# Two gated feed-forward layers around a convolution, pooling and state-space mixer

A Trainium2 kernel in Tile, and a series of changes to it. Each change is traced through the code, then its result is given.

The kernel runs one trunk step on a residual `h` of 1024 features by 520 columns: a first feed-forward layer, a mixer, a second feed-forward layer and a final norm. `mm3` takes operands split into a high and a low part and accumulates three matmuls per product in PSUM. Each feed-forward layer takes its 22 blocks of width 128 in chunks of 8, 8 and 6; `plain_out` and `step` build the gates and `down` or `down_by_half` adds the chunk's result to `h`. During the second layer the generator `new_states` also updates sixteen recurrent-state blocks and writes them to `nss`. Tile sets the semaphores, hands out the slots of each tag and may reorder ready work, while `tc.keep_in_program_order` pins chosen instructions.

## The inputs

The reference program's inputs, by name, type and shape:

~~~text
x_prompt: float32 [1, 512, 1024]
x_sample: float32 [8, 1, 1024]
state_pool: float32 [1, 8, 15, 512]
state_conv: float32 [1, 8, 3, 1536]
state_ssm: float32 [1, 8, 16, 64, 128]
ffn1_norm: float32 [1, 1024]
ffn1_w_gate: float32 [1, 1024, 2816]
ffn1_w_up: float32 [1, 1024, 2816]
ffn1_w_down: float32 [1, 2816, 1024]
mix_norm: float32 [1, 1024]
w_in: float32 [1, 1024, 3088]
w_pool: float32 [1, 4, 128, 128]
pool_scale: float32 [1, 512]
conv_w: float32 [1, 4, 1536]
conv_b: float32 [1, 1536]
dt_bias: float32 [1, 16]
a_log: float32 [1, 16]
d_skip: float32 [1, 16]
ssd_norm: float32 [1, 1024]
w_out: float32 [1, 1536, 1024]
ffn2_norm: float32 [1, 1024]
ffn2_w_gate: float32 [1, 1024, 2816]
ffn2_w_up: float32 [1, 1024, 2816]
ffn2_w_down: float32 [1, 2816, 1024]
final_norm: float32 [1024]
~~~

## The kernel

This version passes the check below. Parts that the changes do not touch are left out, as marked.

~~~python
from contextlib import ExitStack, nullcontext
import numpy as np
import concourse.bass as bass
import concourse.tile as tile
from concourse import mybir
from concourse._compat import with_exitstack
F32 = mybir.dt.float32
F32R = mybir.dt.float32r
AF = mybir.ActivationFunctionType
ALU = mybir.AluOpType
PSUM = bass.MemoryType.PSUM
DRAM = bass.MemoryType.DRAM
P = 128
D = 1024
SEQ = 512
NS = 8
NT = SEQ + NS
HB = NT // 2
HALVES = (slice(0, HB), slice(HB, NT))
KD = D // P
FFN = 2816
KF = FFN // P
EPS = 1e-6
NH = 16
CH = 128
NC = SEQ // CH
WINDOWS = (2, 4, 8, 16)
PAST = 15
NX = 8
CHUNKS = (8, 8, 6)
NG = 9
ON_ACT = 4
CONV_PLAN = (
# ... lines 34 to 36 left out
GATE_PLAN = (
# ... lines 38 to 40 left out
LAST_PLAN = "h0 h2 h1 n0 h3 n1 n2 n3"
SAMPLE_U = 3 + SEQ
LU = SAMPLE_U + 4 * NS
SAMPLE_P = PAST + SEQ
LP = SAMPLE_P + 16 * NS
VEC = {}
# ... lines 47 to 51 left out
NVEC = _o
@with_exitstack
def tile_trunk_step(ctx: ExitStack, tc: tile.TileContext, ins: dict, outs: dict):
    nc = tc.nc
    def pool(name, side, **kw):
        return tc.alloc_tile_pool(name=name, bufs=1, side=side, reuse_waits="tile", **kw)
    cst = ctx.enter_context(tc.tile_pool(name="cst", bufs=1, side="left"))
    act = ctx.enter_context(tc.tile_pool(name="act", bufs=1, side="left"))
    wp = ctx.enter_context(tc.tile_pool(name="wp", bufs=3, side="right"))
    tmp = ctx.enter_context(tc.tile_pool(name="tmp", bufs=3, side="right"))
    dr = ctx.enter_context(tc.tile_pool(name="dr", bufs=1, space=DRAM))
    ps = [None]
    def bank(name):
        return ps[0].tile([P, 512], F32, tag="ps", name=name)
    vx = act.tile([P, NVEC + KD * NT], F32, tag="h", name="h")
    vec = vx[:, :NVEC]
    h = vx[:, NVEC:].rearrange("p (d t) -> p d t", d=KD)
    def v(name, i, n=P):
        return vec[:n, VEC[name] + i : VEC[name] + i + 1]
    ones = cst.tile([P, P], F32, tag="ones", name="ones")
    nc.vector.memset(ones, 1.0)
    eps = cst.tile([P, 1], F32, tag="eps", name="eps")
    nc.vector.memset(eps, EPS)
    def raw_pair(name):
        return wp.tile([P, 2, 1024], F32, tag="raw", bufs=2, name=f"raw_{name}")
    half = []
    def raw_tile(name):
        if not half:
            t = raw_pair(name)
            half.extend([t[:, 1], t[:, 0]])
        return half.pop()
    def split(src, n, name, hp, nb, tags):
        hi, lo = (hp.tile([P, 1024], F32R, tag=t, bufs=nb, name=f"{t}_{name}")[:, :n] for t in tags)
        h, l = hi, lo
        if len(src.shape) == 3:
            h, l = (t.rearrange("p (j c) -> p j c", j=src.shape[1]) for t in (hi, lo))
        nc.scalar.copy(h, src)
        nc.vector.tensor_tensor(out=l, in0=src, in1=h.bitcast(F32), op=ALU.subtract)
        return hi, lo
    def load_unit(src, n, name):
        raw = raw_tile(name)[:, :n]
        nc.sync.dma_start(out=raw, in_=src)
        return split(raw, n, name, wp, 3, ("whi", "wlo"))
    def mm3(ps, whi, wlo, xhi, xlo, start, stop, pin=False, **kw):
        first = nc.tensor.matmul(ps, whi, xhi, start=start, stop=False, **kw)
        if pin:
            tc.keep_in_program_order(first)
        nc.tensor.matmul(ps, whi, xlo, start=False, stop=False, **kw)
        nc.tensor.matmul(ps, wlo, xhi, start=False, stop=stop, **kw)
    def ws(w, k, m=P):
        return w[:, k * m : (k + 1) * m]
    def stat(name):
        return (act.tile([P, NT], F32, tag="acc", name=f"acc_{name}"),
                act.tile([P, NT], F32, tag="r", name=f"r_{name}"))
    def new_x(xp, name):
        xh = xp.tile([P, KD, NT], F32R, tag="xa", bufs=2, name=f"xh_{name}")
        xl = xp.tile([P, KD, NT], F32R, tag="xa", bufs=2, name=f"xl_{name}")
        return xh, xl, *stat(name)
    def prep(nx, norm, d, hs, name):
        xh, xl, acc, _ = nx
        g = v(norm, d)
        nc.scalar.activation(out=xh[:, d, hs], in_=h[:, d, hs], func=AF.Copy, scale=g)
        nc.vector.scalar_tensor_tensor(out=xl[:, d, hs], in0=h[:, d, hs], scalar=g, in1=xh[:, d, hs].bitcast(F32),
                                       op0=ALU.mult, op1=ALU.subtract)
        sumsq(acc, d, hs, name)
    def sumsq(acc, d, hs, name):
        n = hs.stop - hs.start
        if d == 0:
            nc.scalar.activation(out=acc[:, hs], in_=h[:, d, hs], func=AF.Square)
        else:
            sq = tmp.tile([P, HB], F32, tag="ta", name=f"sq_{name}_{d}")
            nc.scalar.activation(out=sq[:, :n], in_=h[:, d, hs], func=AF.Square)
            nc.vector.tensor_tensor(out=acc[:, hs], in0=acc[:, hs], in1=sq[:, :n], op=ALU.add)
    def squares(nx, wx, d, name):
        if d == 0:
            nc.scalar.activation(out=nx[2], in_=h[:, d], func=AF.Square)
            return
        sq = wx.tile([P, 2, HB], F32, tag="tg", bufs=2, name=f"sq_{name}_{d}").rearrange("p b t -> p (b t)")
        nc.scalar.activation(out=sq, in_=h[:, d], func=AF.Square)
        nc.vector.tensor_tensor(out=nx[2], in0=nx[2], in1=sq, op=ALU.add)
    def rstd(r, acc, hs, width, name):
        ps = bank(f"psr_{name}")[:, : hs.stop - hs.start]
        for k, sq in enumerate(acc):
            nc.tensor.matmul(ps, ones, sq, start=k == 0, stop=k == len(acc) - 1)
        nc.scalar.activation(out=r[:, hs], in_=ps, func=AF.Sqrt, bias=eps, scale=1.0 / width)
        nc.vector.reciprocal(out=r[:, hs], in_=r[:, hs])
    def rstds(nx, name):
        for b, hs in enumerate(HALVES):
            rstd(nx[3], [nx[2][:, hs]], hs, D, f"{name}{b}")
    def new_xt(xp, name):
        return (xp.tile([P, KD // 2, 7, HB], F32R, tag="xth", name=f"xth_{name}"),
                xp.tile([P, KD // 2, 7, HB], F32R, tag="xtl", name=f"xtl_{name}"), *stat(name))
    def scaled(gp, nb, norm, j, name):
        xg = gp.tile([P, 4, HB], F32, tag="g", bufs=nb, name=f"xg_{name}{j}")
        for d, out in ((j, xg[:, 0::3]), (j + KD // 2, xg[:, 1:3])):
            nc.scalar.activation(out=out, in_=h[:, d].rearrange("p (b t) -> p b t", b=2), func=AF.Copy,
                                 scale=v(norm, d))
        return xg
    def prep_pair(nx, gp, nb, xg, j, name):
        xth, xtl, _, _ = nx
        xd = gp.tile([P, 4, HB], F32, tag="g", bufs=nb, name=f"xd_{name}{j}")
# ... lines 153 to 161 left out
    class Ffn:
        def __init__(self, nx, i, wx, gp, direct):
            self.nx, self.i, self.wx, self.gp, self.direct = nx, i, wx, gp, direct
            self.states = None
            self.w, self.A, self.BE, self.ac, self.g, self.tg, self.raw, self.banks, self.behind = ({} for _ in range(9))
        def plain_load(self, f, j=None):
            if f not in self.raw:
                self.raw[f] = raw_pair(f"{self.i}_{f}")
# ... lines 170 to 177 left out
        def plain(self, f, xg, j, us=(0, 1)):
            for u in us:
                if (f, u) not in self.banks:
                    n = f"P{self.i}_{f}{u}"
                    if f == 1 and u == 0:
                        bs = [ps[0].tile([P, 512], F32, tag="A", bufs=2, name=f"{n}{b}") for b in range(2)]
                    else:
                        t = ps[0].tile([P, 2, 512], F32, tag="BE", bufs=2, name=n)
# ... lines 186 to 191 left out
        def plain_out(self, f):
            tg = self.wx.tile([P, 2, HB], F32, tag="tg", bufs=2, name=f"tg{self.i}_{f}")
            g = self.g[f] = self.gp.tile([P, 2, 2, HB], F32R, tag="g", bufs=NG, name=f"g{self.i}_{f}")
            for b, hs in enumerate(HALVES):
                free = nc.vector.tensor_tensor(out=tg[:, b], in0=self.banks[f, 0][b][:, :HB], in1=self.nx[3][:, hs],
                                               op=ALU.mult)
            nc.scalar.activation(out=tg, in_=tg, func=AF.Silu)
            for b in range(2):
                nc.vector.scalar_tensor_tensor(out=tg[:, b], in0=self.banks[f, 1][b][:, :HB], scalar=-1.0, in1=tg[:, b],
                                               op0=ALU.mult, op1=ALU.mult)
            nc.scalar.copy(g[:, 0], tg)
            nc.vector.tensor_tensor(out=g[:, 1], in0=tg, in1=g[:, 0].bitcast(F32), op=ALU.subtract)
            return free.ins
        def load(self, f):
            i, wx, src = self.i, self.wx, ins[f"w{self.i}gu"]
            n = f"{i}_{f}"
            raw = raw_pair(n)
            nc.sync.dma_start(out=raw[:, 0], in_=src[2 * f])
            nc.sync.dma_start(out=raw[:, 1], in_=src[2 * f + 1])
            d1 = split(raw[:, 0], 1024, f"{n}a", wp, 3, ("whi", "wlo"))
            s1 = wx.tile([P, 2, 512], F32, tag="sw", bufs=2, name=f"s1_{n}")
            s2 = wx.tile([P, 2, 512], F32, tag="sw", bufs=2, name=f"s2_{n}")
            up0 = raw[:, 1, :512].unsqueeze(1).to_broadcast([P, 2, 512])
            diag = bass.AP(up0.tensor, up0.offset - 1024, [up0.ap[0], (1536, 2), up0.ap[2]])
            nc.vector.tensor_tensor(out=s1, in0=diag, in1=up0, op=ALU.add)
            nc.vector.tensor_tensor(out=s2[:, 0], in0=s1[:, 1], in1=raw[:, 0, :512], op=ALU.add)
            nc.vector.tensor_tensor(out=s2[:, 1], in0=s2[:, 0], in1=raw[:, 0, 512:], op=ALU.add)
            e1 = split(s1.rearrange("p q c -> p (q c)"), 1024, f"{n}c", wx, 2, ("shi", "slo"))
            e2 = split(s2.rearrange("p q c -> p (q c)"), 1024, f"{n}d", wx, 2, ("shi", "slo"))
            d2 = split(raw[:, 1, 512:], 512, f"{n}b", wp, 3, ("whi", "wlo"))
            self.w[f] = {1: (d1, 0), 2: (d1, 4), 7: (e1, 0), 5: (e1, 4), 6: (e2, 0), 3: (e2, 4), 4: (d2, 0)}
        def product(self, f, p):
            js = range(KD // 2)
            if f not in self.A:
                with tc.issue_after(self.behind[f]) if f in self.behind else nullcontext():
                    self.load(f)
                n = f"{self.i}_{f}"
                self.A[f] = ps[0].tile([P, 512], F32, tag="A", bufs=2, name=f"A{n}")
                self.BE[f] = ps[0].tile([P, 2, 512], F32, tag="BE", bufs=2, name=f"BE{n}")
                self.ac[f] = [self.wx.tile([P, 2, HB], F32, tag="ac", bufs=3, name=f"ac{n}_{q}") for q in range(2)]
            slot, dst, opens = {1: (0, 0, True), 2: (1, 1, True), 5: (3, 2, True), 6: (5, 0, False),
                                3: (2, 2, False), 7: (4, 0, False), 4: (6, 0, False)}[p]
            out = self.A[f] if dst == 0 else self.BE[f][:, dst - 1]
            (whi, wlo), k0 = self.w[f][p]
            xth, xtl = self.nx[:2]
            for j in js:
                mm3(out[:, :HB], ws(whi, k0 + j), ws(wlo, k0 + j), xth[:, j, slot], xtl[:, j, slot], opens and j == 0,
                    j == KD // 2 - 1, skip_group_check=True)
            a, c = self.ac[f]
            keep = {1: a[:, 0], 6: a[:, 1], 7: c[:, 0], 5: c[:, 1]}.get(p)
            if keep is not None:
                nc.scalar.copy(keep, out[:, :HB])
            if p == 7:
                nc.vector.tensor_tensor(out=c[:, 0], in0=c[:, 0], in1=c[:, 1], op=ALU.add)
        def gates(self, f):
            tg = self.tg[f] = self.wx.tile([P, 2, HB], F32, tag="tg", bufs=2, name=f"tg{self.i}_{f}")
            nc.vector.tensor_tensor(out=tg, in0=self.BE[f][:, :, :HB], in1=self.ac[f][0], op=ALU.add)
            nc.vector.tensor_tensor(out=tg, in0=tg, in1=self.nx[3].rearrange("p (b t) -> p b t", b=2), op=ALU.mult)
            nc.scalar.activation(out=tg, in_=tg, func=AF.Silu)
            nc.vector.tensor_tensor(out=tg[:, 1], in0=self.ac[f][1][:, 0], in1=tg[:, 1], op=ALU.mult)
        def close(self, f):
            tg = self.tg[f]
            nc.vector.tensor_tensor(out=tg[:, 0], in0=self.A[f][:, :HB], in1=tg[:, 0], op=ALU.mult)
            g = self.g[f] = self.gp.tile([P, 2, 2, HB], F32R, tag="g", bufs=NG, name=f"g{self.i}_{f}")
            nc.scalar.copy(g[:, 0], tg)
            nc.vector.tensor_tensor(out=g[:, 1], in0=tg, in1=g[:, 0].bitcast(F32), op=ALU.subtract)
        def scales(self):
            rstds(self.nx, f"f{self.i}")
        def rest(self, before, last_chunk):
            lo = 0
            for c, n in enumerate(CHUNKS):
                hi = lo + n
                last = hi == KF
                for f in range(self.direct if c == 0 else lo + 1, hi if last else hi + 1):
                    self.step(f)
                if last:
                    self.product(KF - 1, 4)
                    with tc.high_priority():
                        self.close(KF - 1)
                    wd = before()
                else:
                    self.product(hi + 1, 1)
                    self.product(hi, 4)
                    self.close(hi)
                if last and wd is not None:
                    self.down_by_half(c, lo, last_chunk, wd)
                else:
                    self.down(c, lo, hi, last_chunk if last else None)
                lo = hi
        def step(self, f):
            if self.states is not None and f > 2:
                next(self.states, None)
            if f not in self.A:
                self.product(f, 1)
            if f - 1 not in self.g and f > self.direct:
                self.product(f - 1, 4)
                self.close(f - 1)
            for p in (2, 5, 6, 3, 7) if f == KF - 1 else (5, 6, 3, 7, 2):
                self.product(f, p)
            self.gates(f)
        def down(self, c, lo, hi, after):
            n = hi - lo
            banks, units = {}, {}
            def part(d, ks):
                if d not in units:
                    units[d] = load_unit(ins[f"w{self.i}d"][d, :, lo * P : hi * P], n * P, f"{self.i}d{d}_{c}")
                    banks[d] = ps[0].tile([P, 2, 512], F32, tag="BE", bufs=2, name=f"dn{self.i}_{d}_{c}")
                wh, wl = units[d]
                for b in range(2):
                    for k in ks:
                        g = self.g[lo + k]
                        mm3(banks[d][:, b, :HB], ws(wh, k), ws(wl, k), g[:, 0, b], g[:, 1, b], k == 0, k == n - 1)
            def done(d):
                t = self.wx.tile([P, 2, HB], F32, tag="tg", bufs=2, name=f"td{self.i}_{d}_{c}")
                hd = h[:, d].rearrange("p (b t) -> p b t", b=2)
                nc.vector.scalar_tensor_tensor(out=t, in0=banks[d][:, :, :HB], scalar=-0.5,
                                               in1=self.nx[3].rearrange("p (b t) -> p b t", b=2), op0=ALU.mult,
                                               op1=ALU.mult)
                if after is None:
                    nc.vector.tensor_tensor(out=hd, in0=t, in1=hd, op=ALU.add)
                    return
                for b, hs in enumerate(HALVES):
                    nc.vector.tensor_tensor(out=h[:, d, hs], in0=t[:, b], in1=h[:, d, hs], op=ALU.add)
                    after(d, b, hs)
            first = 0
            if after is not None:
                part(0, range(n - 1))
                part(1, range(n - 1))
                part(0, range(n - 1, n))
                done(0)
                part(1, range(n - 1, n))
                done(1)
                first = 2
            for d in range(first, KD):
                part(d, range(n))
                done(d)
        def down_by_half(self, c, lo, after, wd):
            n = KF - lo
            banks, units = {}, []
            for d in range(KD):
                src, name = ins[f"w{self.i}d"][d, :, lo * P :], f"{self.i}d{d}_{c}"
                raw = raw_tile(name)[:, : n * P]
                nc.sync.dma_start(out=raw, in_=src)
                if d < 4:
                    home = (wp, 3, ("whi", "wlo")) if d < 2 else (self.wx, 2, ("shi", "slo"))
                    units.append(split(raw, n * P, name, *home))
                    continue
                hi, lw = (wd.tile([P, n * P], F32R, tag=t, bufs=KD - 4, name=f"{t}_{name}") for t in ("dhi", "dlo"))
                nc.scalar.copy(hi, raw)
                nc.vector.tensor_tensor(out=lw, in0=raw, in1=hi.bitcast(F32), op=ALU.subtract)
                units.append((hi, lw))
            def part(d, b, ks):
                if (d, b) not in banks and d % 4 < 2:
                    t = ps[0].tile([P, 2, 512], F32, tag="BE", bufs=2, name=f"dh{self.i}_{d}{b}")
                    banks[d, b], banks[d + 1, b] = t[:, 0], t[:, 1]
                elif (d, b) not in banks:
                    banks[d, b] = ps[0].tile([P, 512], F32, tag="A", bufs=2, name=f"dh{self.i}_{d}{b}")
                wh, wl = units[d]
                for k in ks:
                    g = self.g[lo + k]
                    mm3(banks[d, b][:, :HB], ws(wh, k), ws(wl, k), g[:, 0, b], g[:, 1, b], k == 0, k == n - 1,
                        pin=b == 1 and k == 0)
            def done(d, b):
                hs = HALVES[b]
                t = self.wx.tile([P, 2, HB], F32, tag="tg", bufs=2, name=f"th{self.i}_{d}{b}")[:, 0]
                nc.vector.scalar_tensor_tensor(out=t, in0=banks[d, b][:, :HB], scalar=-0.5, in1=self.nx[3][:, hs],
                                               op0=ALU.mult, op1=ALU.mult)
                nc.vector.tensor_tensor(out=h[:, d, hs], in0=t, in1=h[:, d, hs], op=ALU.add)
                after(d, b, hs)
            for d in range(3):
                part(d, 0, range(n - 1))
            for b in range(2):
                for d in range(KD):
                    part(d, b, range(n - 1, n) if b == 0 and d < 3 else range(n))
                    done(d, b)
    def ffn_psum(name):
        ps[0] = tc.alloc_tile_pool(name=name, bufs=2, space=PSUM, reuse_waits="tile")
# ... lines 369 to 374 left out
    for j in range(KD // 2):
        for d in (j, j + KD // 2):
            q = slice(NVEC + d * NT if d else 0, NVEC + (d + 1) * NT)
            nc.sync.dma_start(out=vx[:, q], in_=ins["x"][:, q])
        ffn1.plain_load(0, j)
        xg1.append(scaled(g1, NG, "ffn1_norm", j, "f1"))
        with tc.high_priority():
            for d in (j, j + KD // 2):
# ... lines 383 to 395 left out
    def before1():
        xt1.release()
        xa.append(pool("xa", "left"))
    def after1(d, b, hs):
        if not nx2:
            nx2.append(new_x(xa[0], "mx"))
        prep(nx2[0], "mix_norm", d, hs, f"mx{d}{b}")
    ffn1.rest(before1, after1)
    g1.release()
    wx1.release()
    ps[0].release()
    f2 = {}
    def open_f2():
        ps[0].release()
        ffn_psum("ppf2")
        f2["wx"], f2["xt"] = pool("wx2", "right"), pool("xt2", "right")
        f2["xg"] = pool("xg2", "right")
        f2["ffn"] = Ffn(new_xt(f2["xt"], "f2"), 2, f2["wx"], None, 1)
    def fin(d, b, hs):
        nx = f2["ffn"].nx
        if b:
            with tc.high_priority():
                squares(nx, f2["wx"], d, "f2")
        j = d - KD // 2
        if j >= 0 and b:
            f2[j] = scaled(f2["xg"], 4, "ffn2_norm", j, "f2")
    def fill(j):
        if not j:
            f2["ffn"].plain_load(0)
        f2["ffn"].plain(0, f2[j], j)
        prep_pair(f2["ffn"].nx, f2["xg"], 4, f2[j], j, "f2")
    ps[0] = tc.alloc_tile_pool(name="ppm", bufs=8, space=PSUM, reuse_waits="tile")
    mixer(tc, ins, outs, dict(locals()))
    f2["xg"].release()
    xa[0].release()
    g2 = f2["ffn"].gp = pool("g2", "left")
    f2["st"] = pool("st2", "left")
    f2["ffn"].states = f2["states"](f2["st"])
    with tc.high_priority():
        f2["ffn"].scales()
        f2["ffn"].behind[2] = f2["ffn"].plain_out(0)
    last = act.tile([P, NT], F32, tag="acc", name="acc_last")
    res = []
    def before2():
        f2["xt"].release()
        f2["hg"] = pool("hg", "right")
        res.append(f2["hg"].tile([P, KD, NT], F32, tag="hg", name="hg"))
        res.append(f2["hg"].tile([P, NT], F32, tag="rl", name="r_last"))
        return f2["hg"]
    todo, late = [], []
    def after2(d, b, hs):
        hg = res[0]
        if (d, b) == (0, 1):
            finish(0, [last[:, HALVES[0]]])
        elif b and todo:
            todo.pop(0)()
        if b and d >= KD - 2:
            late.append(tmp.tile([P, HB], F32, tag="ta", name=f"sq_last{d}"))
            nc.scalar.activation(out=late[-1], in_=h[:, d, hs], func=AF.Square)
        else:
            sumsq(last, d, hs, f"l{d}{b}")
        if (d, b) == (KD - 1, 1):
            nc.vector.tensor_scalar(out=hg[:, d, hs], in0=h[:, d, hs], scalar1=v("final_norm", d), scalar2=None,
                                    op0=ALU.mult)
            finish(1, [last[:, hs], *late])
            while todo:
                todo.pop(0)()
            return
        nc.scalar.activation(out=hg[:, d, hs], in_=h[:, d, hs], func=AF.Copy, scale=v("final_norm", d))
    def finish(b, sqs):
        hs, hg, rl = HALVES[b], *res
        ps = bank(f"psl{b}")
        for k, sq in enumerate(sqs):
            nc.tensor.matmul(ps[:, :HB], ones, sq, start=k == 0, stop=k == len(sqs) - 1)
        cuts = (0, HB // 2, HB)
        quarters = [slice(cuts[i], cuts[i + 1]) for i in range(2)]
        for q in quarters:
            nc.scalar.activation(out=rl[:, hs][:, q], in_=ps[:, q], func=AF.Sqrt, bias=eps, scale=1.0 / D)
        def inverse(q):
            tc.keep_in_program_order(nc.vector.reciprocal(out=rl[:, hs][:, q], in_=rl[:, hs][:, q]))
        def out(d):
            tc.keep_in_program_order(
                nc.vector.tensor_tensor(out=hg[:, d : d + 2, hs], in0=hg[:, d : d + 2, hs],
                                        in1=rl[:, hs].unsqueeze(1).to_broadcast([P, 2, HB]), op=ALU.mult))
            nc.sync.dma_start(out=outs["y"][:, d : d + 2, hs], in_=hg[:, d : d + 2, hs])
        todo.extend([lambda q=q: inverse(q) for q in quarters])
        todo.extend([lambda d=d: out(d) for d in range(0, KD, 2)])
    f2["ffn"].rest(before2, after2)
    for p in (ps[0], f2["st"], g2, f2["hg"], f2["wx"]):
        p.release()
def mixer(tc, ins, outs, e):
    nc = tc.nc
    cst, act, wp, tmp, dr, pool = (e[x] for x in ("cst", "act", "wp", "tmp", "dr", "pool"))
    ones = e["ones"]
    bank, load_unit, mm3, ws, v, rstd, rstds, vec, h, nx2, raw_tile, open_f2, fin, fill = (
        e[x] for x in ("bank", "load_unit", "mm3", "ws", "v", "rstd", "rstds", "vec", "h", "nx2", "raw_tile",
                       "open_f2", "fin", "fill"))
    xh, xl, _, r = nx2[0]
    xa = e["xa"][0]
    mp = pool("mx", "right")
    ident = cst.tile([P, P], F32, tag="ident", name="ident")
    nc.sync.dma_start(out=ident, in_=ins["ident"])
    tri = cst.tile([P, P], F32, tag="tri", name="tri")
    nc.sync.dma_start(out=tri, in_=ins["tri"])
    sel = cst.tile([48, NH], F32, tag="sel", name="sel")
    nc.sync.dma_start(out=sel, in_=ins["sel"])
    rcnt = cst.tile([P, PAST], F32, tag="rcnt", name="rcnt")
    nc.sync.dma_start(out=rcnt, in_=ins["rcnt"])
    hv = cst.tile([P, 2, NH], F32, tag="hv", name="hv")
    nc.sync.dma_start(out=hv, in_=ins["hv"])
    spool = mp.tile([P, 4, NS, PAST], F32, tag="spool", name="spool")
    nc.sync.dma_start(out=spool, in_=ins["state_pool"])
    sconv = mp.tile([P, 12, NS, 3], F32, tag="sconv", name="sconv")
    nc.sync.dma_start(out=sconv, in_=ins["state_conv"])
    X = mp.tile([P, NX, NT], F32, tag="X", name="X")
    BC = mp.tile([P, 4, NT], F32, tag="BC", name="BC")
    npp = mp.tile([P, 4, PAST], F32, tag="npp", name="npp")
    ncp = mp.tile([P, 12, 3], F32, tag="ncp", name="ncp")
    def inproj(src, name):
        wh, wl = load_unit(src, D, f"in{name}")
        bs = [bank(f"in{name}{b}") for b in range(2)]
        for b, hs in enumerate(HALVES):
            for k in range(KD):
                mm3(bs[b][:, :HB], ws(wh, k), ws(wl, k), xh[:, k, hs], xl[:, k, hs], k == 0, k == KD - 1)
        return bs
    def evac(bs, buf, off, soff, sstep):
        nb = SEQ - HB
        nc.vector.tensor_tensor(out=buf[:, off : off + HB], in0=bs[0][:, :HB], in1=r[:, :HB], op=ALU.mult)
        nc.vector.tensor_tensor(out=buf[:, off + HB : off + SEQ], in0=bs[1][:, :nb], in1=r[:, HB:SEQ], op=ALU.mult)
        nc.vector.tensor_tensor(out=buf[:, soff : soff + sstep * (NS - 1) + 1 : sstep], in0=bs[1][:, nb:HB],
                                in1=r[:, SEQ:NT], op=ALU.mult)
    wdt = raw_tile("dt")[:, : KD * NH].rearrange("p (k h) -> p k h", k=KD)
    nc.sync.dma_start(out=wdt, in_=ins["w_dt"])
    w48 = wp.tile([P, 1024], F32R, tag="whi", name="w48")[:, : KD * 48].rearrange("p (k h) -> p k h", k=KD)
# ... lines 530 to 541 left out
    dv = mp.tile([48, NT], F32, tag="h0", bufs=4, name="dv")
    for b, hs in enumerate(HALVES):
        nc.vector.tensor_tensor(out=dv[:, hs], in0=dtb[b][:48, :HB], in1=r[:48, hs], op=ALU.mult)
    tok = mp.tile([P, 2, NC + 1, NH], F32, tag="tok", name="tok")
    scr_dt = dr.tile([NH, NS], F32, name="scr_dt")
    scr_acs = dr.tile([NC * NH, CH], F32, name="scr_acs")
    shp = [P, NC + 1, NH]
    def token_dt():
# ... lines 550 to 553 left out
        v_, e_, s_, q_ = (mp.tile(shp, F32, tag=f"dt{n}", name=f"dt_{n}") for n in "vesq")
# ... lines 555 to 561 left out
        am = cst.tile([P, NH], F32, tag="am", name="am")
# ... lines 563 to 572 left out
        dta = mp.tile([P, NC, NH], F32, tag="dta", name="dta")
        nc.vector.tensor_tensor(out=dta, in0=dt[:, :NC], in1=am.unsqueeze(1).to_broadcast([P, NC, NH]), op=ALU.mult)
        return dta
    def token_acs(dta):
        ps = bank("psacs")
        nc.tensor.matmul(ps[:, : NC * NH], tri, dta.rearrange("p c h -> p (c h)"), start=True, stop=True)
        nc.tensor.transpose(ps[:NH, 128 : 128 + NS], tok[:NS, 0, NC], ident[:NS, :NS])
        nc.scalar.activation(out=tok[:, 1, :NC], in_=ps[:, : NC * NH].rearrange("p (c h) -> p c h", c=NC),
                             func=AF.Copy, scale=-1.0)
        dts = mp.tile([NH, NS], F32, tag="dts", name="dts")
        nc.scalar.copy(dts, ps[:NH, 128 : 128 + NS])
        nc.sync.dma_start(out=scr_dt, in_=dts)
    def head_acs():
        ps = bank("psah")
        nc.tensor.transpose(ps[: NC * NH, :CH], tok[:, 1, :NC].rearrange("p c h -> p (c h)"), ident)
        ach = mp.tile([NC * NH, CH], F32, tag="ach", name="ach")
        nc.scalar.copy(ach, ps[: NC * NH, :CH])
        nc.sync.dma_start(out=scr_acs, in_=ach)
    def conv(i, bs, dst):
        U = cv[0].tile([P, LP], F32, tag="cu", bufs=6, name=f"U{i}")
        A = cv[0].tile([P, LP], F32, tag="cu", bufs=6, name=f"A{i}")
# ... lines 594 to 598 left out
        def w(j):
            return v("conv_w", 4 * i + j)
# ... lines 601 to 609 left out
    catp = mp.tile([P, 2, 4, NT], F32R, tag="catp", name="catp")
    wph = mp.tile([P, NT], F32R, tag="wph", name="wph")[:, :512]
    wpo = mp.tile([P, 512], F32R, tag="wpo", name="wpo")
    def pool_weights():
        wpl = raw_tile("wpl")[:, :512]
        nc.sync.dma_start(out=wpl, in_=ins["w_pool"])
        nc.scalar.copy(wph, wpl)
        nc.vector.tensor_tensor(out=wpo, in0=wpl, in1=wph.bitcast(F32), op=ALU.subtract)
    def pooling(g):
        w = WINDOWS[g]
        bs = inproj(ins["w_in"][12 + g], f"p{g}")
        U = cv[0].tile([P, LP], F32, tag="cu", bufs=6, name=f"PU{g}")
# ... lines 622 to 626 left out
        while step < w:
            nxt = cv[0].tile([P, LP], F32, tag="cu", bufs=6, name=f"PW{g}_{step}")
# ... lines 629 to 637 left out
        def centre():
            for q in (slice(PAST + w - 1, PAST + SEQ), sx):
                nc.vector.scalar_tensor_tensor(out=cur[:, q], in0=cur[:, q], scalar=1.0 / w, in1=U[:, q],
                                               op0=ALU.mult, op1=ALU.subtract)
            for q, t in ((slice(PAST, PAST + SEQ), slice(0, SEQ)), (sx, slice(SEQ, NT))):
                nc.scalar.copy(catp[:, 0, g, t], cur[:, q])
                nc.vector.tensor_tensor(out=catp[:, 1, g, t], in0=cur[:, q], in1=catp[:, 0, g, t].bitcast(F32),
                                        op=ALU.subtract)
        def mix():
            for b, hs in enumerate(HALVES):
                ps = bank(f"pm{g}{b}")
                mm3(ps[:, :HB], ws(wph, g), ws(wpo, g), catp[:, 0, g, hs], catp[:, 1, g, hs], True, True)
                sc = v("pool_scale", g)
                nc.scalar.activation(out=catp[:, 0, g, hs], in_=ps[:, :HB], func=AF.Copy, scale=sc)
                nc.vector.scalar_tensor_tensor(out=catp[:, 1, g, hs], in0=ps[:, :HB], scalar=sc,
                                               in1=catp[:, 0, g, hs].bitcast(F32), op0=ALU.mult, op1=ALU.subtract)
        return centre, mix
    sdt = mp.tile([P, NX, NS], F32, tag="sdt", name="sdt")
    sdec = cst.tile([P, NX, NS], F32, tag="sdec", name="sdec")
    sxdt = cst.tile([P, NX, NS], F32, tag="sxdt", name="sxdt")
    ysm = mp.tile([P, NX, NS], F32, tag="ysm", name="ysm")
    sbc = mp.tile([P, 2, NS], F32, tag="sbc", name="sbc")
    junk = act.tile([P, NT], F32, tag="acc", name="junk")[:, :P]
    scr_bc = dr.tile([NS, 512], F32, name="scr_bc")
    def rows_bc(b, a, g):
        return scr_bc.rearrange("b (a g n) -> b a g n", a=2, g=2)[b, a, g].unsqueeze(0).to_broadcast([P, P])
    def sample_decay():
        for j in range(2):
            nc.sync.dma_start(
                out=sdt[64 * j : 64 * j + 64],
                in_=scr_dt.rearrange("(q j) t -> j q t", j=2)[j].unsqueeze(0).to_broadcast([64, NX, NS]))
        aexp = cst.tile([P, NX], F32, tag="aexp", name="aexp")
        tc.keep_in_program_order(nc.scalar.activation(out=aexp, in_=vec[:, VEC["a_log"] : VEC["a_log"] + NX], func=AF.Exp))
        nc.vector.tensor_tensor(out=sdec, in0=sdt, in1=aexp.unsqueeze(2).to_broadcast([P, NX, NS]), op=ALU.mult)
        nc.scalar.activation(out=sdec, in_=sdec, func=AF.Exp, scale=-1.0)
    def sample_bc():
        bcs = bank("bcs")
        for j in range(4):
            nc.tensor.transpose(bcs[:NS, j * P : (j + 1) * P], BC[:, j, SEQ:NT], ident)
        bct = mp.tile([NS, 512], F32, tag="h0", bufs=4, name="bct")
        nc.scalar.copy(bct, bcs[:NS, :])
        nc.sync.dma_start(out=scr_bc, in_=bct)
        dots = bank("dots")[:, : 2 * NS]
        nc.vector.tensor_tensor(out=sbc, in0=BC[:, 0:2, SEQ:NT], in1=BC[:, 2:4, SEQ:NT], op=ALU.mult)
        nc.tensor.matmul(dots, ones, sbc.rearrange("p g b -> p (g b)"), start=True, stop=True)
        nc.scalar.copy(sbc, dots.rearrange("p (g b) -> p g b", g=2))
    def sample_x(g):
        gs = slice(4 * g, 4 * g + 4)
        nc.vector.tensor_tensor(out=sxdt[:, gs], in0=sdt[:, gs], in1=X[:, gs, SEQ:NT], op=ALU.mult)
    def sample(b, g):
        cb = tmp.tile([P, HB], F32, tag="ta", name=f"cb{b}{g}")[:, :P]
        nc.sync.dma_start(out=cb, in_=rows_bc(b, 1, g))
        h0 = mp.tile([P, 4, P], F32, tag="h0", bufs=4, name=f"h0_{b}{g}")
        nc.sync.dma_start(out=h0, in_=ins["state_ssm"][:, b, 4 * g : 4 * g + 4])
        for q in range(4):
            tc.keep_in_program_order(
                nc.vector.scalar_tensor_tensor(out=junk, in0=h0[:, q], scalar=1.0, in1=cb, op0=ALU.mult, op1=ALU.mult,
                                               accum_out=ysm[:, 4 * g + q, b : b + 1]))
    def sample_y(g):
        gs = slice(4 * g, 4 * g + 4)
        xb = mp.tile([P, 4, NS], F32, tag="xb", name=f"xb{g}")
        nc.vector.tensor_tensor(out=xb, in0=sxdt[:, gs], in1=sbc[:, g : g + 1].to_broadcast([P, 4, NS]), op=ALU.mult)
        nc.vector.tensor_tensor(out=ysm[:, gs], in0=ysm[:, gs], in1=sdec[:, gs], op=ALU.mult)
        nc.vector.tensor_tensor(out=ysm[:, gs], in0=ysm[:, gs], in1=xb, op=ALU.add)
    def new_states(wx):
        def load(b, g):
            br = wx.tile([P, P], F32, tag="sb", bufs=2, name=f"br{b}{g}")
            tc.keep_in_program_order(nc.sync.dma_start(out=br, in_=rows_bc(b, 0, g)))
            hs = wx.tile([P, 4, P], F32, tag="sh", bufs=2, name=f"hs{b}{g}")
            tc.keep_in_program_order(nc.sync.dma_start(out=hs, in_=ins["state_ssm"][:, b, 4 * g : 4 * g + 4]))
            return br, hs
        todo = [(b, g) for g in range(2) for b in range(NS)]
        ahead = load(*todo[0])
        for i, (b, g) in enumerate(todo):
            yield
            br, hs = ahead
            if i + 1 < len(todo):
                ahead = load(*todo[i + 1])
            o = wx.tile([P, 4, P], F32, tag="so", bufs=2, name=f"so{b}{g}")
            for q in range(4):
                j = 4 * g + q
                for t, u, s in ((o, br, sxdt), (hs, hs[:, q], sdec)):
                    tc.keep_in_program_order(
                        nc.scalar.activation(out=t[:, q], in_=u, func=AF.Copy, scale=s[:, j, b : b + 1]))
            nc.gpsimd.dma_start(out=hs, in_=o, accum_op=ALU.add)
            nc.gpsimd.dma_start(out=outs["nss"][:, b, 4 * g : 4 * g + 4], in_=hs)
    e["f2"]["states"] = new_states
    hst = mp.tile([P, 2, 512], F32, tag="hst", name="hst")
    pair = {}
    def ssd_a(c, g):
        cs = slice(c * CH, (c + 1) * CH)
        pb = bank(f"pb{c}{g}")
        nc.tensor.transpose(pb[:, :P], BC[:, g, cs], ident)
        nc.tensor.matmul(pb[:, P : 2 * P], BC[:, g, cs], BC[:, 2 + g, cs], start=True, stop=True)
        bt = mp.tile([P, P], F32, tag="bt", bufs=3, name=f"bt{c}{g}")
        nc.scalar.copy(bt, pb[:, :P])
        scm = mp.tile([P, P], F32, tag="scm", bufs=3, name=f"scm{c}{g}")
        nc.vector.tensor_tensor(out=scm, in0=pb[:, P : 2 * P], in1=tri, op=ALU.mult)
        px = bank(f"px{c}{g}")
        for q in range(4):
            nc.tensor.transpose(px[:, q * P : (q + 1) * P], X[:, 4 * g + q, cs], ident)
        ab = mp.tile([P, 8, P], F32, tag="ab", bufs=3, name=f"ab{c}{g}")
        nc.sync.dma_start(out=ab, in_=scr_acs[c * NH + 8 * g : c * NH + 8 * g + 8].unsqueeze(0).to_broadcast([P, 8, P]))
        dtc = tok[:, 0, c, 8 * g : 8 * g + 8]
        atc = tok[:, 1, c, 8 * g : 8 * g + 8]
        we = mp.tile([P, 8], F32, tag="we", bufs=2, name=f"we{c}{g}")
        nc.gpsimd.tensor_tensor(out=we, in0=ab[:, :, CH - 1], in1=atc, op=ALU.subtract)
        nc.scalar.activation(out=we, in_=we, func=AF.Exp)
        E = cd = None
        if c > 0:
            E = mp.tile([P, 4, P], F32, tag="E", bufs=2, name=f"E{c}{g}")
            for j in range(2):
                nc.scalar.activation(out=E[64 * j : 64 * j + 64], in_=ab[64 * j : 64 * j + 64, j::2, :], func=AF.Exp)
            cd = mp.tile([P, 8], F32, tag="cd", bufs=2, name=f"cd{c}{g}")
            nc.scalar.activation(out=cd, in_=ab[:, :, CH - 1], func=AF.Exp)
        G = ab
        for q in range(ON_ACT):
            nc.scalar.activation(out=G[:, q], in_=ab[:, q], func=AF.Relu, scale=-1.0, bias=atc[:, q : q + 1])
        for q in range(ON_ACT, 8):
            nc.vector.tensor_scalar(out=G[:, q], in0=ab[:, q], scalar1=atc[:, q : q + 1], scalar2=0.0,
                                    op0=ALU.subtract, op1=ALU.min)
        nc.scalar.activation(out=G[:, :ON_ACT], in_=G[:, :ON_ACT], func=AF.Exp, scale=-1.0)
        held["exp"] = nc.scalar.activation(out=G[:, ON_ACT:], in_=G[:, ON_ACT:], func=AF.Exp)
        xdt = mp.tile([P, 8, 64], F32, tag="xdt", bufs=2, name=f"xdt{c}{g}")
        nc.vector.tensor_tensor(out=xdt, in0=px.rearrange("p (a b) -> p a b", a=8),
                                in1=dtc.unsqueeze(2).to_broadcast([P, 8, 64]), op=ALU.mult)
        xw = mp.tile([P, 8, 64], F32, tag="xw", bufs=2, name=f"xw{c}{g}")
        nc.gpsimd.tensor_tensor(out=xw, in0=xdt, in1=we.unsqueeze(2).to_broadcast([P, 8, 64]), op=ALU.mult)
        nc.vector.tensor_tensor(out=G, in0=G, in1=scm.unsqueeze(1).to_broadcast([P, 8, P]), op=ALU.mult)
        pair[c, g] = bt, xdt, xw, G, E, cd
    def ssd_b(c, g):
# ... lines 769 to 796 left out
    def zproj(j):
        if not zbox:
            zbox.append(cv[0].tile([P, NX, NT], F32, tag="zs", name="zs"))
        bs = inproj(ins["w_in"][16 + j], f"z{j}")
        for b, hs in enumerate(HALVES):
            nc.vector.tensor_tensor(out=zbox[0][:, j, hs], in0=bs[b][:, :HB], in1=r[:, hs], op=ALU.mult)
    def wout(cat, j, d2, fin=None):
        wh, wl = load_unit(ins["w_out"][j, d2], 1024, f"wo{j}{d2}")
        for d in (2 * d2, 2 * d2 + 1):
            for b, hs in enumerate(HALVES):
                ps = bank(f"wo{j}_{d}{b}")
                for k in range(4):
                    i = (d % 2) * 4 + k
                    mm3(ps[:, :HB], ws(wh, i), ws(wl, i), cat[:, 0, k, hs], cat[:, 1, k, hs], k == 0, k == 3)
                nc.vector.tensor_tensor(out=h[:, d, hs], in0=ps[:, :HB], in1=h[:, d, hs], op=ALU.add)
                if fin is not None:
                    fin(d, b, hs)
    cats = {}
    def gate(g):
        zs = zbox[0]
        gs = slice(4 * g, 4 * g + 4)
        sample_y(g)
        with tc.issue_after(held["exp"].ins):
            nc.scalar.activation(out=zs[:, gs], in_=zs[:, gs], func=AF.Silu)
        for q in range(4):
            i = 4 * g + q
            nc.vector.scalar_tensor_tensor(out=X[:, i, SEQ:NT], in0=X[:, i, SEQ:NT], scalar=v("d_skip", i),
                                           in1=ysm[:, i], op0=ALU.mult, op1=ALU.add)
            nc.vector.tensor_tensor(out=zs[:, i], in0=X[:, i], in1=zs[:, i], op=ALU.mult)
    def gate_out(g):
        zs = zbox[0]
        ry = mp.tile([P, NT], F32, tag="wph", name=f"yr{g}")
# ... lines 829 to 832 left out
        cat = cats[g] = xa.tile([P, 2, 4, NT], F32R, tag="xa", bufs=2, name=f"catg{g}")
# ... lines 834 to 841 left out
    def samples(n):
        for _ in range(n):
            if smp:
                sample(*smp.pop(0))
    pooled, box = [], {}
    def ssd(c):
        return c % NC, c // NC
    def outs_a():
        nc.sync.dma_start(out=outs["ncp"], in_=ncp)
        nc.sync.dma_start(out=outs["ncs"], in_=sconv)
        nc.sync.dma_start(out=outs["npp"], in_=npp)
        nc.sync.dma_start(out=outs["nps"], in_=spool)
# ... lines 854 to 875 left out
    def run(plan):
        for t in plan.split():
            stages[t[0]](int(t[1:]))
# ... lines 879 to 888 left out
def _feat(a):
    n = a.shape[-1] // P
    return np.moveaxis(a.reshape(*a.shape[:-1], n, P), (-1, -2), (0, 1))
def _units(w):
    k, m = w.shape
    return np.ascontiguousarray(w.reshape(k // P, P, m // P, P).transpose(2, 1, 0, 3).reshape(m // P, P, k))
# ... lines 895 to 931 left out
_OUTS = {"y": (P, KD, NT), "npp": (P, 4, PAST), "ncp": (P, 12, 3), "nsp": (P, D), "nps": (P, 4, NS, PAST),
         "ncs": (P, 12, NS, 3), "nss": (P, NS, NX, P)}
def kernel(**inputs):
# ... lines 935 to 938 left out
    ins = {n[3:]: nc.dram_tensor(n, a.shape, mybir.dt.from_np(a.dtype), kind="ExternalInput").ap()
           for n, a in arrays.items()}
    outs = {n: nc.dram_tensor(f"out_{n}", s, F32, kind="ExternalOutput").ap() for n, s in _OUTS.items()}
# ... lines 942 to 945 left out
    def rows(t):
        t = np.moveaxis(t, (1, 0), (-2, -1))
        return np.ascontiguousarray(t.reshape(*t.shape[:-2], -1))
# ... lines 949 to 960 left out
~~~

## The check

Each version is built for the chip and then run in the instruction-level simulator with its race detector on. The run must end, and the outputs must be finite and agree with the reference within bounds. A version can fail by a data race (a PSUM bank conflict among them), a semaphore race, a deadlock, NaN or inf, wrong values, a read of memory that it has not written, or a refusal by the build. The simulator fills memory that was never written with NaN and refuses most reads of bytes that still belong to an earlier tile. Tile gives a tile its slot at its first write; tiles of one tag take their slots in the order in which the code first writes them, while other ready work may be reordered; a deadlock over slots is found when the kernel is built.

## Change 1, to the kernel above

~~~diff
--- before.py
+++ after.py
@@ -92,10 +92,8 @@
         raw = raw_tile(name)[:, :n]
         nc.sync.dma_start(out=raw, in_=src)
         return split(raw, n, name, wp, 3, ("whi", "wlo"))
-    def mm3(ps, whi, wlo, xhi, xlo, start, stop, pin=False, **kw):
-        first = nc.tensor.matmul(ps, whi, xhi, start=start, stop=False, **kw)
-        if pin:
-            tc.keep_in_program_order(first)
+    def mm3(ps, whi, wlo, xhi, xlo, start, stop, **kw):
+        nc.tensor.matmul(ps, whi, xhi, start=start, stop=False, **kw)
         nc.tensor.matmul(ps, whi, xlo, start=False, stop=False, **kw)
         nc.tensor.matmul(ps, wlo, xhi, start=False, stop=stop, **kw)
     def ws(w, k, m=P):
@@ -349,8 +347,7 @@
                 wh, wl = units[d]
                 for k in ks:
                     g = self.g[lo + k]
-                    mm3(banks[d, b][:, :HB], ws(wh, k), ws(wl, k), g[:, 0, b], g[:, 1, b], k == 0, k == n - 1,
-                        pin=b == 1 and k == 0)
+                    mm3(banks[d, b][:, :HB], ws(wh, k), ws(wl, k), g[:, 0, b], g[:, 1, b], k == 0, k == n - 1)
             def done(d, b):
                 hs = HALVES[b]
                 t = self.wx.tile([P, 2, HB], F32, tag="tg", bufs=2, name=f"th{self.i}_{d}{b}")[:, 0]
@@ -442,44 +439,34 @@
         res.append(f2["hg"].tile([P, KD, NT], F32, tag="hg", name="hg"))
         res.append(f2["hg"].tile([P, NT], F32, tag="rl", name="r_last"))
         return f2["hg"]
-    todo, late = [], []
     def after2(d, b, hs):
         hg = res[0]
-        if (d, b) == (0, 1):
-            finish(0, [last[:, HALVES[0]]])
-        elif b and todo:
-            todo.pop(0)()
-        if b and d >= KD - 2:
-            late.append(tmp.tile([P, HB], F32, tag="ta", name=f"sq_last{d}"))
-            nc.scalar.activation(out=late[-1], in_=h[:, d, hs], func=AF.Square)
-        else:
-            sumsq(last, d, hs, f"l{d}{b}")
         if (d, b) == (KD - 1, 1):
+            sq = tmp.tile([P, HB], F32, tag="ta", name="sq_last")
+            nc.scalar.activation(out=sq, in_=h[:, d, hs], func=AF.Square)
             nc.vector.tensor_scalar(out=hg[:, d, hs], in0=h[:, d, hs], scalar1=v("final_norm", d), scalar2=None,
                                     op0=ALU.mult)
-            finish(1, [last[:, hs], *late])
-            while todo:
-                todo.pop(0)()
+            finish(1, sq)
             return
+        sumsq(last, d, hs, f"l{d}{b}")
         nc.scalar.activation(out=hg[:, d, hs], in_=h[:, d, hs], func=AF.Copy, scale=v("final_norm", d))
-    def finish(b, sqs):
+        if (d, b) == (KD - 1, 0):
+            finish(0)
+    def finish(b, sq=None):
         hs, hg, rl = HALVES[b], *res
         ps = bank(f"psl{b}")
-        for k, sq in enumerate(sqs):
-            nc.tensor.matmul(ps[:, :HB], ones, sq, start=k == 0, stop=k == len(sqs) - 1)
-        cuts = (0, HB // 2, HB)
-        quarters = [slice(cuts[i], cuts[i + 1]) for i in range(2)]
-        for q in quarters:
-            nc.scalar.activation(out=rl[:, hs][:, q], in_=ps[:, q], func=AF.Sqrt, bias=eps, scale=1.0 / D)
-        def inverse(q):
-            tc.keep_in_program_order(nc.vector.reciprocal(out=rl[:, hs][:, q], in_=rl[:, hs][:, q]))
-        def out(d):
-            tc.keep_in_program_order(
-                nc.vector.tensor_tensor(out=hg[:, d : d + 2, hs], in0=hg[:, d : d + 2, hs],
-                                        in1=rl[:, hs].unsqueeze(1).to_broadcast([P, 2, HB]), op=ALU.mult))
-            nc.sync.dma_start(out=outs["y"][:, d : d + 2, hs], in_=hg[:, d : d + 2, hs])
-        todo.extend([lambda q=q: inverse(q) for q in quarters])
-        todo.extend([lambda d=d: out(d) for d in range(0, KD, 2)])
+        nc.tensor.matmul(ps[:, :HB], ones, last[:, hs], start=True, stop=sq is None)
+        if sq is not None:
+            nc.tensor.matmul(ps[:, :HB], ones, sq, start=False, stop=True)
+        nc.scalar.activation(out=rl[:, hs], in_=ps[:, :HB], func=AF.Sqrt, bias=eps, scale=1.0 / D)
+        cuts = (hs.start, hs.start + HB // 2, hs.stop)
+        for t in (slice(cuts[0], cuts[1]), slice(cuts[1], cuts[2])):
+            n = t.stop - t.start
+            tc.keep_in_program_order(nc.vector.reciprocal(out=rl[:, t], in_=rl[:, t]))
+            for q in (slice(0, 4), slice(4, KD)):
+                nc.vector.tensor_tensor(out=hg[:, q, t], in0=hg[:, q, t],
+                                        in1=rl[:, t].unsqueeze(1).to_broadcast([P, 4, n]), op=ALU.mult)
+                nc.sync.dma_start(out=outs["y"][:, q, t], in_=hg[:, q, t])
     f2["ffn"].rest(before2, after2)
     for p in (ps[0], f2["st"], g2, f2["hg"], f2["wx"]):
         p.release()
~~~

The change unpins the opening second-half matmuls of `down_by_half` and replaces the deferred `todo` and `late` work with one `finish` call at the end of each half. Two things are to be checked: whether the slots of tags `A`, `BE` and `tg` can always be freed without the pin, and whether `last` and `sq` hold each of the `KD` squares exactly once when `finish` sums them.

`A` and `BE` have two slots each. In code order the `BE` tiles are (0,0), (4,0), (0,1), (4,1), each serving `d` and `d + 1`; the `A` tiles are `d` = 2, 3, 6, 7 of half 0, then of half 1. A `BE` tile is last read in `done(d + 1, b)`, an `A` tile in `done(d, b)`, and the tile two places later is first written after that line: `BE` (0,1) after `done(7, 0)`, `A` (6,0) after `done(5, 0)`. Each `tg` tile lives inside one `done`. The pinned reciprocals need only work traced before them. The earliest unissued instruction therefore always finds its slot free, and no circle forms.

For half 0, `sumsq` writes `last[:, hs]` at `d == 0` and adds seven more squares before `finish(0)`: eight, in one matmul. For half 1 it covers `d` = 0 to 6; the branch at (7,1) returns before `sumsq` and puts the eighth square in `sq`. The matmul on `last[:, hs]` opens the bank with `start=True`, and the one on `sq` adds with `start=False`. Each square counts once.

Verdict: it passes the check.

Result: the version passed the check.

## Change 2, on top of change 1

~~~diff
--- before.py
+++ after.py
@@ -432,12 +432,12 @@
         f2["ffn"].scales()
         f2["ffn"].behind[2] = f2["ffn"].plain_out(0)
     last = act.tile([P, NT], F32, tag="acc", name="acc_last")
+    rl = act.tile([P, NT], F32, tag="r", name="r_last")
     res = []
     def before2():
         f2["xt"].release()
         f2["hg"] = pool("hg", "right")
         res.append(f2["hg"].tile([P, KD, NT], F32, tag="hg", name="hg"))
-        res.append(f2["hg"].tile([P, NT], F32, tag="rl", name="r_last"))
         return f2["hg"]
     def after2(d, b, hs):
         hg = res[0]
@@ -453,7 +453,7 @@
         if (d, b) == (KD - 1, 0):
             finish(0)
     def finish(b, sq=None):
-        hs, hg, rl = HALVES[b], *res
+        hs, hg = HALVES[b], res[0]
         ps = bank(f"psl{b}")
         nc.tensor.matmul(ps[:, :HB], ones, last[:, hs], start=True, stop=sq is None)
         if sq is not None:
~~~

The change moves `rl` from the `hg` pool to the `act` pool under tag `r`, the tag of ffn2's `nx[3]`. Two things are to be checked: whether every read of `nx[3]` in `done` can finish before `finish(0)` first writes `rl`, and whether the reciprocals under `tc.keep_in_program_order` leave free the second-half work that releases `nx[3]`.

`act` has `bufs=1`, so tag `r` is one slot, held by `nx[3]`. `done` in `down_by_half` reads it sixteen times: eight reads at `b` = 0 traced before `finish(0)`, eight at `b` = 1 traced after. `rl` takes the slot at its first write, the `Sqrt` of `finish(0)`, which therefore waits for all sixteen. The second-half reads need `A` and `BE` banks, a `tg` tile, `self.g`, `units` and columns 260 to 519 of `h`. None of these comes from `rl`. The waiting `Sqrt` keeps `psl0` occupied, one of two `ps` slots; `psl1` takes the other. All sixteen reads can finish first.

In `finish` only the two reciprocals per half are handed to `tc.keep_in_program_order`. The multiply and the add of `done` are not, and the second-half matmuls carry no pin, so they are ready work that may move ahead of the waiting reciprocals. After `done(7, 1)` has read `nx[3]`, the slot passes to `rl`; `Sqrt`, reciprocals and output multiplies follow, with no earlier reader left.

Verdict: it passes the check.

Result: the version passed the check.

## Change 3, on top of change 2

~~~diff
--- before.py
+++ after.py
@@ -277,8 +277,6 @@
                     self.down(c, lo, hi, last_chunk if last else None)
                 lo = hi
         def step(self, f):
-            if self.states is not None and f > 2:
-                next(self.states, None)
             if f not in self.A:
                 self.product(f, 1)
             if f - 1 not in self.g and f > self.direct:
@@ -321,6 +319,8 @@
                 done(1)
                 first = 2
             for d in range(first, KD):
+                if self.states is not None:
+                    next(self.states)
                 part(d, range(n))
                 done(d)
         def down_by_half(self, c, lo, after, wd):
@@ -428,6 +428,7 @@
     g2 = f2["ffn"].gp = pool("g2", "left")
     f2["st"] = pool("st2", "left")
     f2["ffn"].states = f2["states"](f2["st"])
+    next(f2["ffn"].states)
     with tc.high_priority():
         f2["ffn"].scales()
         f2["ffn"].behind[2] = f2["ffn"].plain_out(0)
@@ -688,19 +689,19 @@
         nc.vector.tensor_tensor(out=ysm[:, gs], in0=ysm[:, gs], in1=xb, op=ALU.add)
     def new_states(wx):
         def load(b, g):
-            br = wx.tile([P, P], F32, tag="sb", bufs=2, name=f"br{b}{g}")
+            br = wx.tile([P, P], F32, tag="sb", bufs=3, name=f"br{b}{g}")
             tc.keep_in_program_order(nc.sync.dma_start(out=br, in_=rows_bc(b, 0, g)))
-            hs = wx.tile([P, 4, P], F32, tag="sh", bufs=2, name=f"hs{b}{g}")
+            hs = wx.tile([P, 4, P], F32, tag="sh", bufs=3, name=f"hs{b}{g}")
             tc.keep_in_program_order(nc.sync.dma_start(out=hs, in_=ins["state_ssm"][:, b, 4 * g : 4 * g + 4]))
             return br, hs
         todo = [(b, g) for g in range(2) for b in range(NS)]
-        ahead = load(*todo[0])
+        ahead = [load(*todo[0]), load(*todo[1])]
         for i, (b, g) in enumerate(todo):
             yield
-            br, hs = ahead
-            if i + 1 < len(todo):
-                ahead = load(*todo[i + 1])
-            o = wx.tile([P, 4, P], F32, tag="so", bufs=2, name=f"so{b}{g}")
+            br, hs = ahead.pop(0)
+            if i + 2 < len(todo):
+                ahead.append(load(*todo[i + 2]))
+            o = wx.tile([P, 4, P], F32, tag="so", bufs=3, name=f"so{b}{g}")
             for q in range(4):
                 j = 4 * g + q
                 for t, u, s in ((o, br, sxdt), (hs, hs[:, q], sdec)):
@@ -708,6 +709,7 @@
                         nc.scalar.activation(out=t[:, q], in_=u, func=AF.Copy, scale=s[:, j, b : b + 1]))
             nc.gpsimd.dma_start(out=hs, in_=o, accum_op=ALU.add)
             nc.gpsimd.dma_start(out=outs["nss"][:, b, 4 * g : 4 * g + 4], in_=hs)
+        yield
     e["f2"]["states"] = new_states
     hst = mp.tile([P, 2, 512], F32, tag="hst", name="hst")
     pair = {}
~~~

The change advances `new_states` from `down` instead of `step`, primes it once, loads two items ahead, and gives tags `sb`, `sh` and `so` three slots each. Two things are to be checked: whether the priming `next` plus those in `down` carry the generator through all of `todo` without exhausting it, and whether each pinned load can get its slot before the pinned activations traced after it.

`todo` holds 2 × 8 = 16 pairs, so the generator has sixteen yields in its loop and one after it. The priming `next` traces loads 0 and 1 and stops at the first. In the second layer `down` serves chunks 0 and 1 with `after` `None`, hence `first = 0` and eight `next` calls each; chunk 2 goes to `down_by_half`, which makes none. Call k of those sixteen processes item k−1, and the sixteenth finishes item 15 and stops at the closing `yield`. All items are written and `StopIteration` is never raised. For the first layer `self.states` is `None`.

When `load(*todo[i + 2])` is traced, items i, i+1 and i+2 need three slots of `sb` and of `sh`, and there are three. Load 2 takes a fresh one; from i = 1 on, load i+2 takes the slot of item i−1. That item's eight activations and two `nc.gpsimd` DMAs were all traced in the trip before. The pinned load thus waits only for earlier code, never for item i's activations traced after it. `so`, also of three, is freed by item i−3.

Verdict: it passes the check.

Result: the version passed the check.

## Change 4, on top of change 2

~~~diff
--- before.py
+++ after.py
@@ -277,8 +277,6 @@
                     self.down(c, lo, hi, last_chunk if last else None)
                 lo = hi
         def step(self, f):
-            if self.states is not None and f > 2:
-                next(self.states, None)
             if f not in self.A:
                 self.product(f, 1)
             if f - 1 not in self.g and f > self.direct:
@@ -321,6 +319,8 @@
                 done(1)
                 first = 2
             for d in range(first, KD):
+                if self.states is not None:
+                    next(self.states)
                 part(d, range(n))
                 done(d)
         def down_by_half(self, c, lo, after, wd):
@@ -688,19 +688,19 @@
         nc.vector.tensor_tensor(out=ysm[:, gs], in0=ysm[:, gs], in1=xb, op=ALU.add)
     def new_states(wx):
         def load(b, g):
-            br = wx.tile([P, P], F32, tag="sb", bufs=2, name=f"br{b}{g}")
+            br = wx.tile([P, P], F32, tag="sb", bufs=3, name=f"br{b}{g}")
             tc.keep_in_program_order(nc.sync.dma_start(out=br, in_=rows_bc(b, 0, g)))
-            hs = wx.tile([P, 4, P], F32, tag="sh", bufs=2, name=f"hs{b}{g}")
+            hs = wx.tile([P, 4, P], F32, tag="sh", bufs=3, name=f"hs{b}{g}")
             tc.keep_in_program_order(nc.sync.dma_start(out=hs, in_=ins["state_ssm"][:, b, 4 * g : 4 * g + 4]))
             return br, hs
         todo = [(b, g) for g in range(2) for b in range(NS)]
-        ahead = load(*todo[0])
+        ahead = [load(*todo[0]), load(*todo[1])]
         for i, (b, g) in enumerate(todo):
             yield
-            br, hs = ahead
-            if i + 1 < len(todo):
-                ahead = load(*todo[i + 1])
-            o = wx.tile([P, 4, P], F32, tag="so", bufs=2, name=f"so{b}{g}")
+            br, hs = ahead.pop(0)
+            if i + 2 < len(todo):
+                ahead.append(load(*todo[i + 2]))
+            o = wx.tile([P, 4, P], F32, tag="so", bufs=3, name=f"so{b}{g}")
             for q in range(4):
                 j = 4 * g + q
                 for t, u, s in ((o, br, sxdt), (hs, hs[:, q], sdec)):
@@ -708,6 +708,7 @@
                         nc.scalar.activation(out=t[:, q], in_=u, func=AF.Copy, scale=s[:, j, b : b + 1]))
             nc.gpsimd.dma_start(out=hs, in_=o, accum_op=ALU.add)
             nc.gpsimd.dma_start(out=outs["nss"][:, b, 4 * g : 4 * g + 4], in_=hs)
+        yield
     e["f2"]["states"] = new_states
     hst = mp.tile([P, 2, 512], F32, tag="hst", name="hst")
     pair = {}
~~~

The change advances `new_states` only from `down`, loads two items ahead, gives tags `sb`, `sh` and `so` three slots each, and adds a closing `yield`. Two things are to be checked: whether three slots let each pinned `load(*todo[i + 2])` be issued ahead of item i's reads, and whether the `next` calls made in `down` carry the generator through every item of `todo`, so that `nss` is fully written.

`sb` and `sh` have three slots, and items i, i+1 and i+2 are the three live when `load(*todo[i + 2])` is traced. Load 2 takes a fresh slot; from i = 1 on, the load takes that of item i−1, whose activations and `nc.gpsimd` DMAs were traced one trip earlier. The loads can be issued ahead of item i's reads.

`todo` has 2 × 8 = 16 pairs. The only `next` calls are in `down`: the second layer enters it for chunks 0 and 1 with `first = 0`, eight calls each, and chunk 2 goes to `down_by_half`, which has none. That makes sixteen. The first call traces loads 0 and 1 and stops at the `yield` of i = 0, before any item is processed. Calls 2 to 16 process items 0 to 14, and the generator rests at the `yield` of i = 15.

Item 15 is (b, g) = (7, 1). Its state is loaded, but its activations and both `nc.gpsimd` DMAs are never traced, so `outs["nss"][:, 7, 4:8]` is never written. The simulator leaves those elements NaN; on a chip nothing in the kernel would set them.

Verdict: it produces NaN or inf.

Result: the version produced NaN or inf.

~~~text
output 0 (1, 512, 1024): relative error 3.060e-06 (under 2e-2 is asked for); farthest at (0, 484, 57): -0.9911456108093262 for -0.9911708235740662
output 1 (8, 1, 1024): relative error 2.215e-06 (under 2e-2 is asked for); farthest at (0, 0, 165): 0.9258696436882019 for 0.9258801937103271
output 2 (1, 1, 15, 512): relative error 2.068e-06 (under 2e-2 is asked for); farthest at (0, 0, 10, 117): 2.613646984100342 for 2.613661766052246
output 3 (1, 1, 3, 1536): relative error 2.242e-06 (under 2e-2 is asked for); farthest at (0, 0, 1, 602): -0.24697166681289673 for -0.24698175489902496
output 4 (1, 1, 16, 64, 128): relative error 6.270e-06 (under 2e-2 is asked for); farthest at (0, 0, 4, 49, 96): 1.3095663785934448 for 1.3095791339874268
[cut]
~~~
